# A change to a kernel

A Trainium2 kernel in Tile. Each change is traced through the code before it is run; then its result is given, and at the end why.

## The inputs

From the reference program:

~~~python
D_MODEL = 1024
BATCH = 1
SEQ = 512
DEPTH = 2
N_A_LAYERS = DEPTH // 2
N_B_LAYERS = DEPTH - N_A_LAYERS
DN_ALPHA = (2 * DEPTH) ** 0.25
DN_BETA = (8 * DEPTH) ** -0.25
SSD_EXPAND = 2
SSD_D_INNER = SSD_EXPAND * D_MODEL
SSD_HEAD_DIM = 64
SSD_N_HEADS = SSD_D_INNER // SSD_HEAD_DIM
SSD_N_GROUPS = 8
SSD_HEADS_PER_GROUP = SSD_N_HEADS // SSD_N_GROUPS
SSD_D_STATE = 128
SSD_CONV = 4
SSD_CHUNK = 128
SSD_GN = SSD_N_GROUPS * SSD_D_STATE
SSD_CONV_DIM = SSD_D_INNER + 2 * SSD_GN
SSD_IN_DIM = 2 * SSD_D_INNER + 2 * SSD_GN + SSD_N_HEADS
SSD_DT_MIN = 0.001
SSD_DT_MAX = 0.1
MLA_N_HEADS = D_MODEL // 128
MLA_Q_RANK = 384
MLA_KV_RANK = 256
MLA_NOPE = 128
MLA_ROPE = 64
MLA_V = 128
ROPE_THETA = 10000.0
Q_BLOCK = 128
MAX_POS_OFFSET = 1024
FFN_HIDDEN = 2816
FFN_CONV = 3
LN_EPS = 1e-5
RMS_EPS = 1e-6
kernel_name = 'yoco_ssd_mla_convffn_deepnorm'
~~~

The reference program's inputs, by name, type and shape:

~~~text
x: float32 [1, 512, 1024]
positions: int32 [1, 512]
ssd_in_proj: float32 [1, 1024, 6176]
ssd_conv_w: float32 [1, 4, 4096]
ssd_conv_b: float32 [1, 4096]
ssd_dt_bias: float32 [1, 32]
ssd_A_log: float32 [1, 32]
ssd_D: float32 [1, 32]
ssd_norm_g: float32 [1, 2048]
ssd_out_proj: float32 [1, 2048, 1024]
kv_down_proj: float32 [1024, 320]
kv_norm_g: float32 [256]
kv_up_k: float32 [256, 1024]
kv_up_v: float32 [256, 1024]
q_down_proj: float32 [1, 1024, 384]
q_norm_g: float32 [1, 384]
q_up_proj: float32 [1, 384, 1536]
attn_out_proj: float32 [1, 1024, 1024]
ffn_up: float32 [2, 1024, 5632]
ffn_conv_w: float32 [2, 3, 5632]
ffn_conv_b: float32 [2, 5632]
ffn_down: float32 [2, 2816, 1024]
ln_mix_g: float32 [2, 1024]
ln_mix_b: float32 [2, 1024]
ln_ffn_g: float32 [2, 1024]
ln_ffn_b: float32 [2, 1024]
~~~

## The kernel

This version passes the check below. Parts that the changes do not touch are left out, as marked.

~~~python
from contextlib import ExitStack
import numpy as np
import concourse.bass as bass
import concourse.tile as tile
from concourse import mybir
from concourse.masks import make_identity
F32 = mybir.dt.float32
F32R = mybir.dt.float32r
BF16 = mybir.dt.bfloat16
I32 = mybir.dt.int32
AF = mybir.ActivationFunctionType
ALU = mybir.AluOpType
AX = mybir.AxisListType
PSUM = bass.MemoryType.PSUM
P = 128
SEQ = 512
NT = SEQ // P
DM = 1024
KT = DM // P
HID = 2816
HT = HID // P
ALPHA = 4.0 ** 0.25
LN_EPS = 1e-5
RMS_EPS = 1e-6
class WStream:
    def __init__(self, k, items, nb, nst, la):
        self.k, self.items, self.nb, self.nst, self.la = k, items, nb, nst, la
        self.loaded = 0
        self.split = 0
        self.done = 0
        self.st = {}
        self.w = {}
    def _load(self):
        i = self.loaded
        src, f = self.items[i]
        t = self.k.wst.tile([P, 1024], F32, name="wst")
        dst = t[:, :f]
        if len(src.shape) == 3:
            dst = dst.rearrange("p (a n) -> p a n", a=src.shape[1])
        self.k.nc.sync.dma_start(dst, src)
        self.st[i] = t
        self.loaded += 1
    def _split(self, nst=None):
# ... lines 44 to 49 left out
        h = self.k.wh.tile([P, 1024], F32R, name="wh")
        l = self.k.wl.tile([P, 1024], F32R, name="wl")
# ... lines 52 to 54 left out
        self.split += 1
        while self.loaded < min(len(self.items), self.split + (self.nst if nst is None else nst)):
            self._load()
    def ahead(self, i, la=None):
        lim = min(len(self.items), i + (self.la if la is None else la) + 1, self.done + self.nb)
        while self.split < lim:
            self._split()
    def get(self, i, la=None):
        self.ahead(i, la)
        assert self.split > i, (i, self.split, self.done)
        return self.w[i]
    def retire(self, i):
        assert i == self.done
        del self.w[i]
        self.done += 1
class K:
    def __init__(self, tc, ctx, nb=6, nst=3, la=4):
# ... lines 72 to 74 left out
        pool = lambda n, b, **kw: ctx.enter_context(tc.tile_pool(name=n, bufs=b, **kw))
# ... lines 76 to 84 left out
        self.warm = self.const.tile([P, P], F32, name="warm")
        nc.vector.memset(self.warm, 1.0)
        self.ident = self.const.tile([P, P], F32, name="ident")
        make_identity(nc, self.ident)
        self.mhalf = self.small.tile([P, 1], F32, name="mhalf")
        nc.gpsimd.memset(self.mhalf, -0.5)
        self.h = self.hp.tile([P, NT, DM], F32, name="h")
        self.pend = []
        self.st = {}
    def new_ht(self):
        self.htt = self.htp.tile([P, KT, 2, SEQ], F32R, name="ht")
        self.ht = [self.htt[:, k] for k in range(KT)]
        return self.ht
    def bank(self):
        return self.ps.tile([P, 512], F32, name="ps")
    def mm_a(self, out, w, xts, ts, c0=None, m=P, first=True, last=True):
        nc = self.nc
        wh, wl = w
        nk = len(xts)
        for p, (w, x) in enumerate(((wh, 0), (wl, 0), (wh, 1))):
            for k in range(nk):
                nc.tensor.matmul(out, w[:, k, :], xts[k][:, x, ts], start=first and p == 0 and k == 0,
                                 stop=last and p == 2 and k == nk - 1, skip_group_check=True)
    def mm_b(self, out, xt, tsl, wh, wl, start, stop):
        nc = self.nc
        nc.tensor.matmul(out, xt[:, 0, tsl], wh, start=start, stop=False, skip_group_check=True)
        nc.tensor.matmul(out, xt[:, 0, tsl], wl, start=False, stop=False, skip_group_check=True)
        nc.tensor.matmul(out, xt[:, 1, tsl], wh, start=False, stop=stop, skip_group_check=True)
    def load_ln(self, gb):
        nc = self.nc
        t = self.lnp.tile([P, 2, DM], F32, name="lngb")
        nc.sync.dma_start(t, gb.rearrange("(o a) d -> o a d", o=1).broadcast_to([P, 2, DM]))
        self.gb = t
    def add_mix(self, i, hf, ps, scale, last=False):
        hs = self.h[:, i, hf * 512:(hf + 1) * 512]
        kw = {}
        if last:
            if i not in self.st:
                self.st[i] = self.small.tile([P, 6], F32, name="lnst", bufs=4)
            kw["accum_out"] = self.st[i][:, hf:hf + 1]
        a, b = (hs, ps) if isinstance(scale, float) else (ps, hs)
        self.nc.vector.scalar_tensor_tensor(hs, a, scale, b, op0=ALU.mult, op1=ALU.add, **kw)
    def ln_apply(self, i):
# ... lines 128 to 132 left out
        junk = self.junk[0].tile([P, DM], BF16, name="lnjunk", tag=self.junk[1])
# ... lines 134 to 142 left out
    def ln_last(self, i, bs, out):
# ... lines 144 to 146 left out
        t = self.small.tile([P, 6], F32, name="lnlast")
        c, qa, qb, sb, nmu, sa = (t[:, j:j + 1] for j in range(6))
        d, q, v, e, rstd = (s[:, j:j + 1] for j in range(1, 6))
        junk = self.junk[0].tile([P, DM], BF16, name="lnjunk", tag=self.junk[1])
# ... lines 151 to 169 left out
    def transpose_h(self, i):
        nc = self.nc
        ts = slice(i * P, (i + 1) * P)
        for q in range(2):
            b = self.bank()
            for j in range(4):
                k = q * 4 + j
                nc.tensor.transpose(b[:, j * P:(j + 1) * P], self.h[:, i, k * P:(k + 1) * P], self.ident)
            bv = b.rearrange("p (k t) -> p k t", k=4)
            hi = self.htt[:, q * 4:(q + 1) * 4, 0, ts]
            nc.scalar.copy(hi, bv)
            nc.vector.tensor_tensor(self.htt[:, q * 4:(q + 1) * 4, 1, ts], bv, hi, op=ALU.subtract)
    def flush(self):
        for f in self.pend:
            f()
        self.pend = []
# ... lines 186 to 198 left out
def conv3_silu_gate(k, pools, bg, bv, cw, c, gt):
# ... lines 200 to 202 left out
    for b, ch in ((bg, c), (bv, c + HT)):
        a = fw.tile([P, SEQ], F32, name="acc")
# ... lines 205 to 213 left out
def ffn(k, ws, base, cwp, gb, la=2, out=None, mid=None):
    nc, tc = k.nc, k.tc
    with ExitStack() as c:
        pool = lambda n, b: c.enter_context(tc.tile_pool(name=n, bufs=b))
        pools = {"fw": pool("fw", 4), "gt": pool("gt", 12), "cw": pool("cw", 1)}
        k.junk = (pools["fw"], "acc")
        cw = pools["cw"].tile([P, 2 * HT, 4], F32, name="cw")
        nc.sync.dma_start(cw, cwp)
        k.load_ln(gb)
        n = base
        for r in range(2):
            gts = []
            def finish(ci, bg, bv):
                gt = pools["gt"].tile([P, 2, SEQ], F32R, name="gt")
                conv3_silu_gate(k, pools, bg, bv, cw, ci, gt)
                gts.append(gt)
            c0 = r * 11
            if k.pend:
                bs = [k.bank() for _ in range(4)]
                wv = lambda i, la=None: [x.rearrange("p (k m) -> p k m", k=KT) for x in ws.get(n + i, la)]
                for i in range(4):
                    if i == 3:
                        k.flush()
                    k.mm_a(bs[i][:, :256], wv(i, 3 - i), k.ht, slice(0, 256))
                for i in range(4):
                    k.mm_a(bs[i][:, 256:], wv(i), k.ht, slice(256, 512))
                    ws.retire(n + i)
                    if i % 2:
                        ws.ahead(n + i + 1)
                        finish(c0 + i // 2, bs[i - 1], bs[i])
                n += 4
                c0 += 2
            for ci in range(c0, r * 11 + 11):
                bg, bv = k.bank(), k.bank()
                ws.ahead(n + 1)
                for b, i in ((bg, n), (bv, n + 1)):
                    w = [x.rearrange("p (k m) -> p k m", k=KT) for x in ws.get(i)]
                    k.mm_a(b, w, k.ht, slice(0, 512))
                    ws.retire(i)
                n += 2
                ws.ahead(n)
                finish(ci, bg, bv)
            if mid and not r:
                mid()
            for hf in range(2):
                sl = slice(hf * 512, (hf + 1) * 512)
                final = r == 1 and hf == 1
                if not final:
                    bs = [k.bank() for _ in range(NT)]
                    for j in range(0, 11, 2):
                        m = min(2, 11 - j)
                        wh, wl = ws.get(n)
                        for jj in range(m):
                            for i in range(NT):
                                k.mm_b(bs[i], gts[j + jj], slice(i * P, (i + 1) * P), wh[:, jj * 512:(jj + 1) * 512],
                                       wl[:, jj * 512:(jj + 1) * 512], j + jj == 0, j + jj == 10)
                        ws.retire(n)
                        n += 1
                    ws.ahead(n)
                    for i in range(NT):
                        k.add_mix(i, hf, bs[i], ALPHA if r == 0 else 1.0, r == 1)
                else:
                    if out is None:
                        k.new_ht()
                    def piece(i, b, c0, c1, retire):
                        for jc in range(6):
                            wh, wl = ws.get(n + jc)
                            for jj in range(2 if jc < 5 else 1):
                                j = jc * 2 + jj
                                o = slice(jj * 512 + c0, jj * 512 + c1)
                                k.mm_b(b, gts[j], slice(i * P, (i + 1) * P), wh[:, o], wl[:, o], j == 0, j == 10)
                            if retire:
                                ws.retire(n + jc)
                    for i in range(NT):
                        if out is not None and i == NT - 1:
                            bs = [k.bank(), k.bank()]
                            for e in range(2):
                                piece(i, bs[e][:, :256], e * 256, e * 256 + 256, e == 1)
                            k.ln_last(i, [v[:, :256] for v in bs], out[i * P:(i + 1) * P, :])
                            continue
                        b = k.bank()
                        piece(i, b, 0, 512, i == NT - 1)
                        if i == NT - 1:
                            ws.ahead(n + 6, la)
                        k.add_mix(i, hf, b, 1.0, True)
                        if out is None and i:
                            k.transpose_h(i - 1)
                        k.ln_apply(i)
                        if out is not None:
                            for f in range(2):
                                fs = slice(f * 512, (f + 1) * 512)
                                nc.sync.dma_start(out[i * P:(i + 1) * P, fs], k.h[:, i, fs])
                    n += 6
    if out is None:
        k.pend = [lambda: k.transpose_h(NT - 1)]
    return n
NH, HD, NG, HPG, NS = 32, 64, 8, 4, 128
GC = HPG * HD
ZW = GC + NH
ZDT = ((0, 3), (3, 5), (5, 8))
XT = ((0, 1), (1, 2), (2, 3), (3, 5), (5, 7), (7, 8))
OUT_AT = {2: 0, 3: 1, 4: 2, 5: 3, 7: 4}
WARM = 9
LAG = [18, 13, 6, 10, 8, 13]
DRAM = bass.MemoryType.DRAM
def ssd_items(xbc, zdt, zw, ow):
    it = []
    for a, b in ZDT:
        it.append((zdt[:, a:b, :], (b - a) * ZW))
    for g in range(NG):
        for t in (16 + g, 24 + g, 2 * g, 2 * g + 1):
            it.append((xbc[t], 1024))
        it += [(zw[j], 1024) for j in (2 * g + 1, 2 * g + 2) if 2 < j + 1 <= 2 * NG]
        if g in OUT_AT:
            it += [(ow[r * P:(r + 1) * P, :], 1024) for r in (2 * OUT_AT[g], 2 * OUT_AT[g] + 1)]
    it += [(ow[r * P:(r + 1) * P, :], 1024) for r in range(2 * NG - 6, 2 * NG)]
    return it
def ssd(k, ws, base, xT, x, cwp, hv, ngp, gb):
    nc, tc = k.nc, k.tc
    with ExitStack() as cx:
        pool = lambda n, b, **kw: cx.enter_context(tc.tile_pool(name=n, bufs=b, **kw))
        one = pool("s1", 1)
        cvp = pool("cv", 8)
        thp = pool("th", 2)
        k.junk = (thp, "th")
        ytp = pool("yt", 7)
        par = pool("s0", 1)
        drp = pool("drp", 1, space=DRAM)
        cw = par.tile([P, 32, 5], F32, name="cw4")
        rstd = par.tile([P, NG, NT], F32, name="rstd")
        ng = par.tile([P, 2, 16], F32, name="ng")
        hb = par.tile([P, 2, NH], F32, name="hb")
        ht = k.new_ht()
        tri = one.tile([P, P], F32, name="tri")
        nc.gpsimd.memset(tri, 1.0)
        nc.gpsimd.affine_select(tri, tri, pattern=[[1, P]], compare_op=ALU.is_ge, fill=0.0, base=0, channel_multiplier=-1)
        ones = one.tile([P, P], F32, name="ones")
        nc.gpsimd.memset(ones, 1.0)
        xv = xT.rearrange("(k p) n -> p k n", p=P)
        warm = k.bank()
        for _ in range(WARM):
            nc.tensor.matmul(warm[:, :P], k.warm, k.warm, start=True, stop=True)
        xs = {}
        w0 = k.wst.tile([P, 1024], F32, name="wst")
        ws.loaded = 1
        for a, e in XT:
            st = ytp.tile([P, 1024], F32, name="xst", tag="yT")
            nc.sync.dma_start(st[:, :(e - a) * 512].rearrange("p (k n) -> p k n", k=e - a), xv[:, a:e, :])
            for j in range(a, e):
                xs[j] = st[:, (j - a) * 512:(j - a + 1) * 512]
            if a < 3:
                nc.sync.dma_start(w0[:, a * ZW:e * ZW].rearrange("p (k m) -> p k m", k=1), ws.items[0][0][:, a:e, :])
            elif e < KT:
                ws._load()
            else:
                nc.sync.dma_start(hb, hv.rearrange("(o a) d -> o a d", o=1).broadcast_to([P, 2, NH]))
        nc.sync.dma_start(cw, cwp)
        nc.sync.dma_start(ng, ngp)
        G = {}
        n = [base]
        def bulk():
            b = k.bank()
            w = [v.rearrange("p (k m) -> p k m", k=KT) for v in ws.get(n[0])]
            k.mm_a(b, w, ht, slice(0, SEQ))
            ws.retire(n[0])
            n[0] += 1
            ws.ahead(n[0])
            return b
        def a_tile(ch):
            b = bulk()
            t = cvp.tile([P, SEQ], F32, name="cv")
            nc.scalar.activation(t, b, AF.Identity, bias=cw[:, ch, 4:5], scale=cw[:, ch, 3:4])
            for d in range(1, 4):
                nc.vector.scalar_tensor_tensor(t[:, d:], b[:, :SEQ - d], cw[:, ch, 3 - d:4 - d], t[:, d:], op0=ALU.mult, op1=ALU.add)
            th = thp.tile([P, SEQ], F32, name="th")
            nc.scalar.activation(th, t, AF.Tanh)
            nc.vector.scalar_tensor_tensor(t, th, 1.0, t, op0=ALU.add, op1=ALU.mult)
            return t
        D = {}
        def dt_part1(bs):
            W = NT * NH
            sc = cvp.tile([P, SEQ], F32, name="cv")
            t0, t1, t2, t3 = (sc[:, i * W:(i + 1) * W] for i in range(4))
            dt = one.tile([P, NT, NH], F32, name="dt")
            dta = one.tile([P, NT, NH], F32, name="dta")
            dtf = dt.rearrange("p c h -> p (c h)")
            hbb = hb.unsqueeze(2)
            for c in range(NT):
                nc.vector.tensor_tensor(t0[:, c * NH:(c + 1) * NH], bs[c][:, GC:ZW], hb[:, 0], op=ALU.add)
            nc.vector.scalar_tensor_tensor(t1, t0, -1.0, t0, op0=ALU.mult, op1=ALU.min)
            nc.scalar.activation(t1, t1, AF.Exp)
            nc.scalar.activation(hb[:, 1], hb[:, 1], AF.Exp)
            nc.vector.tensor_scalar(t2, t1, 2.0, None, op0=ALU.add)
            nc.vector.reciprocal(t2, t2)
            nc.vector.tensor_tensor(t1, t1, t2, op=ALU.mult)
            nc.vector.tensor_tensor(t2, t1, t1, op=ALU.mult)
            nc.vector.tensor_scalar(t3, t2, 2.0 / 17.0, None, op0=ALU.mult)
            for m in (15, 13, 11, 9, 7, 5, 3):
                nc.vector.scalar_tensor_tensor(t3, t3, 2.0 / m, t2, op0=ALU.add, op1=ALU.mult)
            nc.vector.scalar_tensor_tensor(t3, t3, 2.0, t1, op0=ALU.add, op1=ALU.mult)
            nc.vector.scalar_tensor_tensor(dtf, t0, 0.0, t3, op0=ALU.max, op1=ALU.add)
            nc.vector.scalar_tensor_tensor(dta, dt, -1.0, hbb[:, 1].broadcast_to([P, NT, NH]), op0=ALU.mult, op1=ALU.mult)
            D.update(dt=dt, dta=dta)
        def dt_part2():
            dta = D["dta"]
            W = NT * NH
            dtaf = dta.rearrange("p c h -> p (c h)")
            b1, b2 = k.bank(), k.bank()
            for c in range(NT):
                nc.tensor.matmul(b2[:NH, c * P:(c + 1) * P], dta[:, c, :], tri, start=True, stop=True)
            nc.tensor.matmul(b1[:, :W], tri, dtaf, start=True, stop=True)
            nc.tensor.matmul(b1[:, W:2 * W], ones, dtaf, start=True, stop=True)
            cT = cvp.tile([P, SEQ], F32, name="cv")
            nc.scalar.copy(cT[:NH, :], b2[:NH, :])
            cumd = drp.tile([NH, SEQ], F32, name="cumd")
            nc.sync.dma_start(cumd, cT[:NH, :])
            cum = one.tile([P, NT, NH], F32, name="cum")
            ecl = one.tile([P, NT, NH], F32, name="ecl")
            wend = one.tile([P, NT, NH], F32, name="wend")
            fl = lambda t: t.rearrange("p c h -> p (c h)")
            nc.scalar.copy(fl(cum), b1[:, :W])
            nc.vector.tensor_tensor(fl(wend), b1[:, W:2 * W], fl(cum), op=ALU.subtract)
            nc.scalar.activation(fl(ecl), b1[:, W:2 * W], AF.Exp)
            nc.scalar.activation(fl(wend), fl(wend), AF.Exp)
            nc.vector.tensor_tensor(fl(wend), fl(wend), fl(D["dt"]), op=ALU.mult)
            D.update(cum=cum, ecl=ecl, wend=wend, cumd=cumd)
        def bc(t, g, c0, c1, part=P):
            return t[:, c0:c1, g * HPG:(g + 1) * HPG].unsqueeze(3).broadcast_to([P, c1 - c0, HPG, HD])
        def v4(t, c):
            return t.rearrange("p (c k d) -> p c k d", c=c, k=HPG)
        def z_gate(z, b):
            nc.scalar.activation(z, b, AF.Tanh, scale=0.5)
            nc.vector.scalar_tensor_tensor(z, z, 1.0, b, op0=ALU.add, op1=ALU.mult)
        def chain(g):
            S = G[g]
            heads = [(t, e, 2 * t + e) for t in range(2) for e in range(2)]
            def s0():
                W = one.tile([P, HPG, SEQ], F32, name="W")
                S["W"] = W
                nc.sync.dma_start(W, D["cumd"][g * HPG:(g + 1) * HPG, :].unsqueeze(0).broadcast_to([P, HPG, SEQ]))
            def s1():
                bt, ct = S["B"], S["C"]
                b1, b2 = k.bank(), k.bank()
                for c in range(NT):
                    sl = slice(c * P, (c + 1) * P)
                    nc.tensor.matmul(b1[:, sl], bt[:, sl], ct[:, sl], start=True, stop=True)
                for c in range(NT - 1):
                    sl = slice(c * P, (c + 1) * P)
                    nc.tensor.transpose(b2[:, sl], bt[:, sl], k.ident)
                cbm = one.tile([P, NT, P], F32, name="cbm")
                nc.vector.tensor_tensor(cbm, b1.rearrange("p (c t) -> p c t", c=NT), tri.unsqueeze(1).broadcast_to([P, NT, P]), op=ALU.mult)
                bk = one.tile([P, 3 * P], F32, name="bk")
                nc.scalar.copy(bk, b2[:, :3 * P])
                S["bk"], S["cbm"] = bk, cbm
                W = S["W"]
                CE = S["CE"] = one.tile([P, HPG, SEQ - P], F32, name="CE")
                nc.scalar.activation(CE, W[:, :, P:], AF.Exp)
                nc.gpsimd.tensor_tensor(CE, CE, ct[:, P:].unsqueeze(1).broadcast_to([P, HPG, SEQ - P]), op=ALU.mult)
                for h in range(HPG):
                    for c in range(NT):
                        w = W[:, h, c * P:(c + 1) * P]
                        nc.scalar.activation(w, w, AF.Relu, bias=D["cum"][:, c, g * HPG + h:g * HPG + h + 1], scale=-1.0)
                nc.scalar.activation(W, W, AF.Exp, scale=-1.0)
            def s2():
                bb = [k.bank(), k.bank()]
                for c in range(NT):
                    for t in range(2):
                        o = (c % 2) * GC + t * P
                        nc.tensor.transpose(bb[c // 2][:, o:o + P], S["X"][t][:, c * P:(c + 1) * P], k.ident)
                xdt = one.tile([P, NT, GC], F32, name="xdt")
                wx = one.tile([P, NT - 1, GC], F32, name="wx")
                W = S["W"]
                nc.vector.tensor_tensor(W, W, S["cbm"].rearrange("p c t -> p (c t)").unsqueeze(1).broadcast_to([P, HPG, SEQ]), op=ALU.mult)
                for q in range(2):
                    src = v4(bb[q], 2)
                    c0 = 2 * q
                    f = lambda t, a, b: t[:, a:b].rearrange("p c (k d) -> p c k d", k=HPG)
                    nc.vector.tensor_tensor(f(xdt, c0, c0 + 2), src, bc(D["dt"], g, c0, c0 + 2), op=ALU.mult)
                    c1 = min(c0 + 2, 3)
                    nc.vector.tensor_tensor(f(wx, c0, c1), src[:, :c1 - c0], bc(D["wend"], g, c0, c1), op=ALU.mult)
                S.update(xdt=xdt, wx=wx)
            def s3():
                pa, pb = k.bank(), k.bank()
                for c in range(3):
                    o = (pa, pa, pb)[c][:, (c % 2) * GC:(c % 2 + 1) * GC]
                    nc.tensor.matmul(o, S["bk"][:, c * P:(c + 1) * P], S["wx"][:, c, :], start=True, stop=True)
                st = [one.tile([P, GC], F32, name=f"st{c}") for c in range(3)]
                nc.scalar.copy(st[0], pa[:, :GC])
                for c in (1, 2):
                    o = (pa, pa, pb)[c][:, (c % 2) * GC:(c % 2 + 1) * GC]
                    v = lambda t: t.rearrange("p (k d) -> p k d", k=HPG)
                    nc.vector.tensor_tensor(v(st[c]), v(st[c - 1]), bc(D["ecl"], g, c, c + 1)[:, 0], op=ALU.mult)
                    nc.vector.tensor_tensor(st[c], st[c], o, op=ALU.add)
                yb = [k.bank(), k.bank()]
                for c in range(NT):
                    for t, e, h in heads:
                        nc.tensor.matmul(yb[t][e * HD:(e + 1) * HD, c * P:(c + 1) * P], S["xdt"][:, c, h * HD:(h + 1) * HD],
                                         S["W"][:, h, c * P:(c + 1) * P], start=c == 0, stop=c == 0, skip_group_check=True)
                S.update(st=st, yb=yb)
            def s4():
                yb = S["yb"]
                for c in range(1, NT):
                    for t, e, h in heads:
                        nc.tensor.matmul(yb[t][e * HD:(e + 1) * HD, c * P:(c + 1) * P], S["st"][c - 1][:, h * HD:(h + 1) * HD],
                                         S["CE"][:, h, (c - 1) * P:c * P], start=False, stop=True, skip_group_check=True)
                q = [thp.tile([P, SEQ], F32, name="th") for _ in range(2)]
                for t in range(2):
                    j = 2 * g + t
                    y = S["X"][t]
                    nc.vector.scalar_tensor_tensor(y, y, ng[:, 1, j:j + 1], yb[t], op0=ALU.mult, op1=ALU.add)
                    nc.vector.scalar_tensor_tensor(y, y, 0.5, S["z"][t], op0=ALU.mult, op1=ALU.mult)
                    nc.scalar.activation(q[t], y, AF.Square)
                    yt = ytp.tile([P, 2, SEQ], F32R, name="yT")
                    sc = ng[:, 0, j:j + 1]
                    nc.scalar.activation(yt[:, 0, :], y, AF.Copy, scale=sc)
                    nc.vector.scalar_tensor_tensor(yt[:, 1, :], y, sc, yt[:, 0, :], op0=ALU.mult, op1=ALU.subtract)
                    S.setdefault("yT", []).append(yt)
                S["sq"] = one.tile([P, SEQ], F32, name="sq", tag="wx")
                nc.vector.tensor_tensor(S["sq"], q[0], q[1], op=ALU.add)
            def s5():
                b = k.bank()
                for c in range(NT):
                    nc.tensor.matmul(b[32 * c:32 * c + 32, :P], ones[:, :32], S["sq"][:, c * P:(c + 1) * P], start=True, stop=True)
                S["ss"] = one.tile([P, P], F32, name="ss")
                nc.scalar.copy(S["ss"], b[:, :P])
            def s6():
                b = k.bank()
                nc.tensor.transpose(b[:, :P], S["ss"], k.ident)
                rs = rstd[:, g]
                nc.vector.tensor_scalar(rs, b[:, 0:P:32], 1.0 / GC, LN_EPS, op0=ALU.mult, op1=ALU.add)
                nc.gpsimd.tensor_tensor(rs, rs, k.mhalf.broadcast_to([P, NT]), op=ALU.pow)
            S.update(s0=s0, s1=s1, s2=s2, s3=s3, s4=s4, s5=s5, s6=s6)
        T = [0.0]
        todo = []
        ran = {}
        def later(key, fn, t0, after):
            todo.append((key, fn, t0, after))
        def tick(dt_us):
            T[0] += dt_us
            again = True
            while again:
                again = False
                for e in list(todo):
                    key, fn, t0, after = e
                    if T[0] >= t0 and all(p in ran and T[0] >= ran[p] + d for p, d in after):
                        todo.remove(e)
                        fn()
                        ran[key] = T[0]
                        again = True
        def start_w(g):
            G[g]["s0"]()
            ran["w", g] = T[0]
        def z_tile(g, t):
            z = one.tile([P, SEQ], F32, name="zs", bufs=3)
            G[g].setdefault("z", []).append(z)
            z_gate(z, bulk())
            tick(5.2)
        def z_turn():
            zs = G[0]["z"] = [one.tile([P, SEQ], F32, name="zs", bufs=3) for _ in range(2)]
            for t in range(2):
                b = k.bank()
                for c in range(NT):
                    nc.tensor.transpose(b[:, c * P:(c + 1) * P], D["z0"][:, c, t * P:(t + 1) * P], k.ident)
                nc.scalar.copy(zs[t], b)
        def z_dt():
            zs = D["z0"] = one.tile([P, NT, GC], F32, name="z0", tag="CE")
            bs = [k.bank() for _ in range(NT)]
            c = -1
            h0, l0 = k.wh.tile([P, 1024], F32R, name="wh"), k.wl.tile([P, 1024], F32R, name="wl")
            ws.w[0] = h0, l0
            ws.split = 1
            for kk in range(KT):
                t = ht[kk]
                nc.scalar.copy(t[:, 0, :], xs[kk])
                nc.vector.tensor_tensor(t[:, 1, :], xs[kk], t[:, 0, :], op=ALU.subtract)
                if kk in [a for a, _ in ZDT]:
                    c += 1
                    if c:
                        ws._split()
                if not c:
                    o = slice(kk * ZW, (kk + 1) * ZW)
                    nc.scalar.copy(h0[:, o], w0[:, o])
                    nc.vector.tensor_tensor(l0[:, o], w0[:, o], h0[:, o], op=ALU.subtract)
                a, e = ZDT[c]
                wh, wl = (v[:, :(e - a) * ZW].rearrange("p (k m) -> p k m", k=e - a)[:, kk - a] for v in ws.w[n[0] + c])
                for p, (x_, w) in enumerate(((0, wh), (0, wl), (1, wh))):
                    for i in range(NT):
                        nc.tensor.matmul(bs[i][:, :ZW], t[:, x_, i * P:(i + 1) * P], w, start=kk == 0 and p == 0,
                                         stop=kk == KT - 1 and p == 2, skip_group_check=True)
                if kk == e - 1:
                    ws.retire(n[0] + c)
            n[0] += len(ZDT)
            dt_part1(bs)
            nc.vector.tensor_scalar(cw, cw, 0.5, None, op0=ALU.mult)
            ws.ahead(n[0])
            for i in range(NT):
                nc.scalar.activation(zs[:, i, :], bs[i][:, :GC], AF.Tanh, scale=0.5)
                nc.vector.scalar_tensor_tensor(zs[:, i, :], zs[:, i, :], 1.0, bs[i][:, :GC], op0=ALU.add, op1=ALU.mult)
        def yt(r):
            return G[r // 2]["yT"][r % 2]
        def out_part(g, i, stats=False, retire=None):
            w = [ws.get(n[0] + OFF[g] + j) for j in range(2)]
            for hf in range(2):
                b = k.bank()
                o = slice(hf * 512, (hf + 1) * 512)
                for j in range(2):
                    k.mm_b(b, G[g]["yT"][j], slice(i * P, (i + 1) * P), w[j][0][:, o], w[j][1][:, o], j == 0, j == 1)
                    if retire and hf == 1:
                        ws.retire(n[0] + OFF[g] + j)
                k.add_mix(i, hf, b, rstd[:, g, i:i + 1], stats)
        def out_block(g):
            OFF[g] = 0
            for i in range(NT):
                out_part(g, i, retire=i == NT - 1)
                if i == NT - 1:
                    n[0] += 2
                    ws.ahead(n[0])
                tick(2.6)
        OFF = {}
        for g in range(NG):
            G[g] = {}
            chain(g)
        for g in range(NG):
            S = G[g]
            if g == 0:
                z_dt()
            S["B"] = a_tile(16 + g)
            if g == 1:
                nc.sync.dma_start(k.h, x.rearrange("(i p) d -> p i d", p=P))
            if g == 2:
                for i in range(NT):
                    nc.scalar.mul(k.h[:, i, :], k.h[:, i, :], ALPHA)
            tick(5.2)
            S["C"] = a_tile(24 + g)
            def v1(g=g):
                if g:
                    G[g - 1]["s4"]()
                if g > 1:
                    G[g - 2]["s6"]()
                G[g]["s1"]()
            def v2(g=g):
                if g:
                    G[g - 1]["s5"]()
                G[g]["s2"]()
            def v3(g=g):
                if g == NG - 1:
                    G[g - 1]["s6"]()
                G[g]["s3"]()
                if g + 1 < NG:
                    start_w(g + 1)
            later((1, g), v1, T[0] + LAG[0], [(("w", g), 0.0)])
            if g == 0:
                def dt2():
                    dt_part2()
                    start_w(0)
                later("dt2", dt2, T[0] + LAG[5], [])
            tick(5.2)
            S["X"] = [a_tile(2 * g)]
            tick(5.2)
            S["X"].append(a_tile(2 * g + 1))
            if g == 0:
                z_turn()
            later((2, g), v2, T[0] + LAG[1], [((1, g), LAG[3])])
            later((3, g), v3, 0.0, [((2, g), LAG[2])])
            if g == NG - 1:
                later((4, g), S["s4"], 0.0, [((3, g), 5.0)])
                later((5, g), S["s5"], 0.0, [((4, g), LAG[4])])
                later((6, g), S["s6"], 0.0, [((5, g), 2.6)])
            tick(5.2)
            if g:
                z_tile(g, 1)
            if g + 1 < NG:
                z_tile(g + 1, 0)
            if g == NG - 1:
                k.load_ln(gb)
            if g in OUT_AT:
                out_block(OUT_AT[g])
        out_block(NG - 3)
        OFF.update({NG - 2: 0, NG - 1: 2})
        for i in range(2):
            out_part(NG - 2, i)
            tick(2.6)
        while todo:
            tick(1.0)
        k.new_ht()
        for i in range(NT):
            if i >= 2:
                out_part(NG - 2, i, retire=i == NT - 1)
            if i == NT - 1:
                k.transpose_h(1)
            out_part(NG - 1, i, stats=True, retire=i == NT - 1)
            if i == NT - 1:
                n[0] += 4
                ws.ahead(n[0], 2)
            if i == 2:
                k.transpose_h(0)
            k.ln_apply(i)
    k.pend = [lambda: k.transpose_h(NT - 2), lambda: k.transpose_h(NT - 1)]
    return n[0]
AH, QR, KVR, RD = 8, 384, 256, 64
SCALE = (128 + 64) ** -0.5
TWO_PI_HI = 6.28125
TWO_PI_MID = 0.0019340515136718750
TWO_PI_LO = 2.0 * np.pi - TWO_PI_HI - TWO_PI_MID
ROUND = 12582912.0
def mla_items(dw, vw, rw, hw, ow):
    it = [(dw[j], 1024) for j in range(4)] + [(dw[j][:, :768], 768) for j in (4, 5)]
    rv = rw.rearrange("(k p) n -> p k n", p=P)
    it += [(rv[:, 0:2, :], 1024), (rv[:, 2:3, :], 512)]
    vv = vw.rearrange("(k p) n -> p k n", p=P)
    it += [(vv[:, :, hf * 512:(hf + 1) * 512], 1024) for hf in range(2)]
    it += [(hw[h], 640) for h in range(AH)]
    it += [(ow[j * P:(j + 1) * P, :], 1024) for j in range(AH)]
    return it
def rope_tables(k, pos, freq):
    nc = k.nc
    c = k.const
    N = NT * 32
    pi = k.small.tile([P, NT], I32, name="posi")
    nc.sync.dma_start(pi, pos)
    fr = k.small.tile([P, 32], F32, name="freq")
    nc.sync.dma_start(fr, freq.broadcast_to([P, 32]))
    pf = k.small.tile([P, NT], F32, name="posf")
    nc.vector.tensor_copy(pf, pi)
    cs = c.tile([P, 2, NT, 32], F32, name="cossin")
    t = c.tile([P, 2, N], F32, name="ropet")
    a, m = t[:, 0], t[:, 1]
    v = lambda x: x.rearrange("p (c f) -> p c f", c=NT)
    nc.vector.tensor_tensor(v(a), pf.unsqueeze(2).broadcast_to([P, NT, 32]), fr.unsqueeze(1).broadcast_to([P, NT, 32]), op=ALU.mult)
    nc.vector.tensor_scalar(m, a, float(1.0 / (2.0 * np.pi)), ROUND, op0=ALU.mult, op1=ALU.add)
    nc.vector.tensor_scalar(m, m, ROUND, None, op0=ALU.subtract)
    for w in (TWO_PI_HI, TWO_PI_MID, TWO_PI_LO):
        nc.vector.scalar_tensor_tensor(a, m, -float(w), a, op0=ALU.mult, op1=ALU.add)
    lim = float(np.float32(3.1415925))
    sn = cs[:, 1].rearrange("p c f -> p (c f)")
    co = cs[:, 0].rearrange("p c f -> p (c f)")
    nc.vector.tensor_scalar(sn, a, lim, -lim, op0=ALU.min, op1=ALU.max)
    nc.vector.tensor_scalar(co, a, float(np.pi / 2), None, op0=ALU.add)
    nc.vector.tensor_scalar(m, co, float(np.pi), -2.0 * float(np.pi), op0=ALU.is_gt, op1=ALU.mult)
    nc.vector.tensor_tensor(co, co, m, op=ALU.add)
    nc.vector.tensor_scalar(co, co, lim, -lim, op0=ALU.min, op1=ALU.max)
    csf = cs.rearrange("p a c f -> p (a c f)")
    nc.scalar.activation(csf, csf, AF.Sin)
    k.cs = cs
def rope(k, dst, ps, i, nh, tmp):
    nc = k.nc
    cos = k.cs[:, 0, i, :].unsqueeze(1).broadcast_to([P, nh, 32])
    sin = k.cs[:, 1, i, :].unsqueeze(1).broadcast_to([P, nh, 32])
    x1, x2 = ps[:, :, 0:32], ps[:, :, 32:64]
    d1, d2 = dst[:, :, 0:32], dst[:, :, 32:64]
    t = tmp[:, :, 0:32]
    nc.vector.tensor_tensor(d1, x1, cos, op=ALU.mult)
    nc.vector.tensor_tensor(t, x2, sin, op=ALU.mult)
    nc.vector.tensor_tensor(d1, d1, t, op=ALU.subtract)
    nc.vector.tensor_tensor(d2, x2, cos, op=ALU.mult)
    nc.vector.tensor_tensor(t, x1, sin, op=ALU.mult)
    nc.vector.tensor_tensor(d2, d2, t, op=ALU.add)
def mla(k, ws, base, ngp, gb):
    nc, tc = k.nc, k.tc
    with ExitStack() as cx:
        pool = lambda n, b, **kw: cx.enter_context(tc.tile_pool(name=n, bufs=b, **kw))
        one = pool("a1", 1)
        otp = pool("ot", 7)
        two = pool("a2", 2)
        k.junk = (one, "E3")
        ng = one.tile([P, QR + KVR], F32, name="ang", tag="E3")
        nc.sync.dma_start(ng, ngp.broadcast_to([P, QR + KVR]))
        mi = k.const.tile([P, 2, P], F32R, name="cmask", tag="ropet")
        mask, identr = mi[:, 0], mi[:, 1]
        nc.vector.tensor_copy(identr, k.ident)
        m0 = one.tile([P, P], F32, name="cmask0", tag="E0")
# ... lines 785 to 788 left out
        cTt = one.tile([P, 5, 2, SEQ], F32R, name="cT")
        cT = [cTt[:, j] for j in range(5)]
        ka = one.tile([P, SEQ], F32R, name="ka")
        kb = one.tile([P, SEQ], F32R, name="kb")
        qr = one.tile([P, NT, AH * RD], F32, name="qr")
        n = [base]
        tok = {}
        def down(i):
# ... lines 797 to 807 left out
            for c, (j, o, kk, off, w) in enumerate(plan):
                wh, wl = ws.get(n[0] + j)
                last = o.shape[1] == QR and kk == 7 or o.shape[1] != QR and kk == 7
                k.mm_b(o, ht[kk], ts, wh[:, off:off + w], wl[:, off:off + w], kk == 0, last)
                if i == NT - 1 and (c == len(plan) - 1 or plan[c + 1][0] != j):
                    ws.retire(n[0] + j)
            if i == NT - 1:
                n[0] += 6
                ws.ahead(n[0])
            t = one.tile([P, 768], F32, name="ctok", tag=f"PT{i % 2}")
            ss = two.tile([P, 2, 2], F32, name="css")
# ... lines 819 to 826 left out
            tmp = one.tile([P, AH, 32], F32, name="rtmp", tag="E1")
# ... lines 828 to 843 left out
        V = {}
        voff = [2]
        def v_tile(i, hf, retire=False):
            b = k.bank()
            wh, wl = ws.get(n[0] + voff[0] + hf)
            for kk in range(2):
                k.mm_b(b, cT[3 + kk], slice(i * P, (i + 1) * P), wh[:, kk * 512:(kk + 1) * 512], wl[:, kk * 512:(kk + 1) * 512], kk == 0, kk == 1)
            if not V:
                V["t"] = k.htp.tile([P, KT, 2, SEQ], F32R, name="ht")
            v = V["t"][:, 2 * i + hf]
            nc.scalar.copy(v[:, 0], b)
            nc.vector.tensor_tensor(v[:, 1], b, v[:, 0], op=ALU.subtract)
            V[i, hf] = v
        def qr_tile(i):
            b = k.bank()
            w = [ws.get(n[0] + j) for j in range(2)]
            for kk in range(3):
                o = (kk % 2) * 512
                k.mm_b(b, cT[kk], slice(i * P, (i + 1) * P), w[kk // 2][0][:, o:o + 512], w[kk // 2][1][:, o:o + 512], kk == 0, kk == 2)
            tmp = one.tile([P, AH, 32], F32, name="rtmp", tag="E1")
            rope(k, qr[:, i].rearrange("p (h d) -> p h d", h=AH), b.rearrange("p (h d) -> p h d", h=AH), i, AH, tmp)
# ... lines 865 to 870 left out
        H = {}
        def qk(h, off=0):
            S = H.setdefault(h, {})
# ... lines 874 to 876 left out
            k.mm_a(bk, [v[:, 3:5] for v in w], cT[3:], slice(0, SEQ))
            if not off:
                ws.retire(n[0])
                n[0] += 1
                ws.ahead(n[0])
            for nm, b, sc in (("q", bq, SCALE), ("k", bk, 1.0)):
                t = one.tile([P, 2, SEQ], F32R, name=f"{nm}T")
# ... lines 884 to 886 left out
        def qk_rope(h):
            if h % 2 == 0:
                b = k.bank()
                for i in range(NT):
                    nc.tensor.transpose(b[:, i * P:(i + 1) * P], qr[:, i, h * RD:(h + 2) * RD], k.ident)
                for e in range(2):
                    t = one.tile([P, SEQ], F32R, name=f"qrT{e}")
                    s = b[e * RD:(e + 1) * RD, :]
                    nc.scalar.activation(t[:RD], s, AF.Copy, scale=SCALE)
                    nc.vector.scalar_tensor_tensor(t[RD:], s, SCALE, t[:RD], op0=ALU.mult, op1=ALU.subtract)
                    H.setdefault(h + e, {})["r"] = t
        def scores(h):
            S = H[h]
            S["E"] = []
            for i in range(NT):
                b = k.bank()
                L = (i + 1) * P
                qs = slice(i * P, L)
                o = b[:, :L]
                q, kk, r = S["q"], S["k"], S["r"]
                mm = lambda l, m, s, e: nc.tensor.matmul(o, l, m, start=s, stop=e, skip_group_check=True)
                mm(q[:, 0, qs], kk[:, 0, :L], True, False)
                mm(q[:, 0, qs], kk[:, 1, :L], False, False)
                mm(q[:, 1, qs], kk[:, 0, :L], False, False)
                mm(r[:, qs], ka[:, :L], False, False)
                mm(r[:, qs], kb[:, :L], False, False)
                nc.tensor.matmul(b[:, qs], identr, mask, start=False, stop=True, skip_group_check=True)
                m = two.tile([P, 4], F32, name="smx", bufs=4)
                nc.vector.tensor_reduce(m[:, 0:1], o, axis=AX.X, op=ALU.max, negate=True)
                e = one.tile([P, L], F32, name=f"E{i}")
                nc.scalar.activation(e, o, AF.Exp, bias=m[:, 0:1], accum_out=m[:, 1:2])
# ... lines 918 to 920 left out
        def ptrans(h):
            S = H[h]
            S["P"] = []
            for j in range(NT):
                b = k.bank()
                for i in range(j, NT):
                    nc.tensor.transpose(b[:, i * P:(i + 1) * P], S["E"][i][:, j * P:(j + 1) * P], k.ident)
                t = one.tile([P, 2, SEQ - j * P], F32R, name=f"PT{j}")
                nc.scalar.copy(t[:, 0], b[:, j * P:])
                nc.vector.tensor_tensor(t[:, 1], b[:, j * P:], t[:, 0], op=ALU.subtract)
                S["P"].append(t)
        def pv(h):
            S = H.pop(h)
            b = k.bank()
            vs = slice((h % 4) * P, (h % 4 + 1) * P)
            for j in range(NT):
                v, p = V[j, h // 4], S["P"][j]
                o = b[:, j * P:]
                mm = lambda l, m, s, e: nc.tensor.matmul(o, l, m, start=s, stop=e, skip_group_check=True)
                mm(v[:, 0, vs], p[:, 0], j == 0, False)
                mm(v[:, 0, vs], p[:, 1], False, False)
                mm(v[:, 1, vs], p[:, 0], False, j == NT - 1)
            t = otp.tile([P, 2, SEQ], F32R, name="oT")
# ... lines 944 to 947 left out
        def out_piece(k0, nk, i, scale, stats):
            w = [ws.get(n[0] + j) for j in range(nk)]
            bs = [k.bank(), k.bank()]
            for hf in range(2):
                for j in range(nk):
                    o = slice(hf * 512, (hf + 1) * 512)
                    k.mm_b(bs[hf], oT[k0 + j], slice(i * P, (i + 1) * P), w[j][0][:, o], w[j][1][:, o], j == 0, j == nk - 1)
                    if i == NT - 1 and hf == 1:
                        ws.retire(n[0] + j)
                if i == NT - 1 and hf == 1:
                    ws.ahead(n[0] + nk, 2)
                k.add_mix(i, hf, bs[hf], scale, stats)
# ... lines 960 to 985 left out
        for h in range(AH):
            if h + 1 < AH:
                qk(h + 1)
                qk_rope(h + 1)
            else:
                k.load_ln(gb)
                out_piece(0, 2, 0, ALPHA, False)
# ... lines 993 to 1001 left out
        for i in range(NT):
            out_piece(2, 6, i, 1.0, True)
            if i:
                k.transpose_h(i - 1)
# ... lines 1006 to 1008 left out
_INS = ['x', 'xT', 'pos', 'freq', 'xbc', 'zdt', 'zw', 'cw4', 'hv', 'sng', 'sow', 'dw', 'vw', 'rw', 'hw', 'aow', 'ang', 'up', 'down', 'cw3', 'gb']
_OUTS = [((SEQ, DM), 'float32')]
# ... lines 1011 to 1057 left out
def kernel(**inputs):
# ... lines 1059 to 1063 left out
    for name in _INS:
        v = np.ascontiguousarray(laid[name])
        arrays[f"in_{name}_dram"] = v
        args.append(nc.dram_tensor(f"in_{name}_dram", v.shape, mybir.dt.from_np(v.dtype), kind="ExternalInput").ap())
    for i, (shape, dtype) in enumerate(_OUTS):
        args.append(nc.dram_tensor(f"out_{i}_dram", shape, mybir.dt.from_np(np.dtype(dtype)), kind="ExternalOutput").ap())
# ... lines 1070 to 1074 left out
~~~

## The check

Each version is built for the chip and then run in the instruction-level simulator with its race detector on. The run must end, and the outputs must be finite and agree with the reference within bounds. A version can fail by a data race, a semaphore race, a deadlock, NaN or inf, wrong values, a read of memory that it has not written, or a refusal by the build. The simulator fills memory that was never written with NaN and refuses most reads of bytes that still belong to an earlier tile. Tile gives a tile its slot at its first write; tiles of one tag take their slots in the order in which the code first writes them, while other ready work may be reordered; a deadlock over slots is found when the kernel is built. The race detector takes semaphore waits and drains, with what follows from them, as order. Queue order serves between TensorE's matmuls and transposes, except in the row-tile case below; on another engine it does not order a compute instruction's write after an earlier compute instruction's read, whatever the distance. It also counts as data races, when nothing orders them, two engines on one PSUM bank and 32-partition quadrant, reads included; two matmuls from different row tiles of one tiling mode into one bank and quadrant; and two Pool instructions in which different Q7 cores both read or both write the same 16 partitions, the cores being counted from each operand's start partition. A wait on an engine's compute instruction covers its earlier compute instructions. Most reads of SBUF or PSUM bytes last written under another tensor's name are refused, padding included.

## Change 1, to the kernel above

~~~diff
--- before.py
+++ after.py
@@ -314,7 +314,7 @@
 XT = ((0, 1), (1, 2), (2, 3), (3, 5), (5, 7), (7, 8))
 OUT_AT = {2: 0, 3: 1, 4: 2, 5: 3, 7: 4}
 WARM = 9
-LAG = [18, 13, 6, 10, 8, 13]
+LAG = [18, 13, 6, 16, 8, 13]
 DRAM = bass.MemoryType.DRAM
 def ssd_items(xbc, zdt, zw, ow):
     it = []
~~~

### Trace

1. The diff has one hunk: `LAG[3]` goes from 10 to 16. It is read only in `later((2, g), v2, T[0] + LAG[1], [((1, g), LAG[3])])`, so it sets the earliest trace time of `v2` (`s5(g-1)`, `s2(g)`). Through `(3, g)` and `start_w(g + 1)` it also moves `v3`, the next `v1` and the calls inside them. No shape, tag or operand changes; only emission order does. It touches the order on banks `ps`, tags `zs`, `cv`, `W`, and on `rstd` and `yT`.

2. First trips. Ticks are 5.2, and 2.6 in `out_block`. g=0: `(1,0)` has t0 = 5.2+18 = 23.2 and `dt2` has 18.2. `dt2` runs at 20.8 and sets `w0`; `v1(0)` runs at 26.0. g=1: `v2(0)` needs 26+16 = 42.0, so it runs at 46.8 (with 10 it ran at 36.4). `v3(0)` needs 52.8 and runs at 57.2, followed in the same tick by `v1(1)` (t0 49.2), which emits `s4(0)`.

3. Can the late `s4(0)` starve `zs` (`bufs=3`) or the banks? `z_turn` takes two slots and `z_tile(1,0)` the third. `z_tile(1,1)` and `z_tile(2,0)` are now both emitted before `s4(0)`, each holding a bank until a slot frees. `s4(0)` frees them and needs from `s3(0)` only `pa, pb` and two `yb`: six banks in all if both z banks wait. The bank count is in `__init__`, left out; PSUM has 8 banks per partition by the Trainium skill's PSUM page. With 8 available no cycle forms here; the exact count is not printed.

4. Does `cv` (8) run short? Live around g=2: two X of g=0 until `s4(0)`, then B, C and two X of g=1; B and C of g=2 make eight. `s4(0)` and `s1(1)` are emitted at 57.2, before the g=2 tiles. This closes.

5. Are `yT` and `rstd` of each group emitted before the `out_part` that reads them? `s4(g-1)` and `s6(g-2)` sit in `v1(g)`; `s6(6)` alone sits in `v3(7)` by `if g == NG - 1: G[g - 1]["s6"]()`.
g=2: `v2(1)` needs 73.2, runs 78.0; `v3(1)` needs 84.0, runs 88.4, with `v1(2)` (t0 80.4) giving `s6(0)`. `out_block(0)` follows at 88.4, so it is in order, to 98.8.
g=3: `v2(2)` at 109.2, `v3(2)` at 119.6, `v1(3)` at 124.8; `out_block(1)` begins at 130.0, in order, to 140.4.

6. Middle and later trips. g=4: `v2(3)` needs 140.8, runs 145.6; `v3(3)` 156.0; `v1(4)` 166.4; `out_block(2)` from 171.6. g=5: `v2(4)` 187.2, `v3(4)` 197.6, `v1(5)` 208.0, `out_block(3)` from 213.2 to 223.6. g=6: `v2(5)` 228.8, `v3(5)` 239.2, `v1(6)` 249.6 (`s6(4)`), end 254.8. All in order.

7. g=7: `v2(6)` needs 265.6, runs 270.4. `v3(6)` needs 276.4, runs 280.8, and `v1(7)` (t0 278.0) runs in that tick with `s4(6)`, `s6(5)`, `s1(7)`. `out_block(4)` ends at 291.2 and `out_block(5)` ends at 301.6; both have their `rstd`. `v2(7)` needs 296.8 and runs at 299.0, so `(3,7)` needs 305.0.

8. After `out_block(NG - 3)`, T is 301.6. `for i in range(2): out_part(NG - 2, i)` emits group 6, i=0 at 301.6 and i=1 at 304.2. Only the next tick, 306.8, runs `v3(7)` and hence `s6(6)`. So `k.add_mix(i, hf, b, rstd[:, g, i:i + 1], stats)` reads `rstd[:, 6, 0]` and `[:, 6, 1]` before any write to those columns. `yT` for group 6 exists, so no Python lookup stops it.

9. Is the count consistent with the passing constant? With 10: `v1(7)` at 280.8, `v2(7)` needs 290.8 and runs 291.2, `v3(7)` needs 297.2 and runs 299.0, before 301.6. So `s6(6)` preceded the read there. Tile derives dependencies in traced order, so the later write becomes a write after the read and cannot feed it.

10. Could another write fill those columns? `rstd` is one tile of `par`, `bufs=1`; its only writes are `rs = rstd[:, g]` in each `s6`, four columns per group. None but that of `s6(6)`, emitted later, covers group 6. The bytes read are unwritten on every schedule.

11. Ranking: the certain fault is the read of the unwritten `rstd` columns by VectorE as a pointer scalar. NaN in `k.h` would be its consequence, since unwritten memory is filled with NaN; the cause, met first, is the read. Slot starvation is only possible and closed where checked. The forecast is a failure by reading never-written memory.

Verdict before the run: it reads memory that it has not written, or goes out of bounds (chance of passing: 3 in 100).

### Result

The version read memory that it had not written, or went out of bounds.

~~~text
RuntimeError: Attempt to read data for sbuf tensor rstd_112 (id: 11) accessed memory that's uninitialized
~~~

## Trying a fix

Step 8 found this fault: `rstd` in the message is the tile whose group 6 columns `out_part(NG - 2, i)` reads before `s6(6)`, inside `v3(7)`, is emitted. The repair must hold that loop until `(3, NG - 1)` has run, leaving `LAG[3]` at 16.

~~~diff
--- before.py
+++ after.py
@@ -691,4 +691,6 @@
         out_block(NG - 3)
         OFF.update({NG - 2: 0, NG - 1: 2})
+        while (3, NG - 1) not in ran:
+            tick(1.0)
         for i in range(2):
             out_part(NG - 2, i)
~~~

T goes from 301.6 to 305.6, where `v3(7)` emits `s6(6)` and `s3(7)`; only then does `out_part(NG - 2, 0)` read `rstd`. `s4(7)` follows at 310.8, after both early parts. Meanwhile the two `yb` banks stay held, but the parts' banks are freed by `add_mix`, whose inputs are all emitted, so no cycle forms. Earlier blocks keep their order, and the failing version already passed the build. A hidden race or deadlock in the altered tail is the remaining, small risk. Chance of passing: 92 in 100.

The patched version passed the check.

The pass confirms that holding the loop until `(3, NG - 1)` has run is enough; it does not test the clock counts, and the patched version was not run on a chip. The patch cures the fault and keeps `LAG[3]` at 16. It gives up emitting the two early group 6 parts ahead of `v3(7)`. Calling `s6(6)` in `v2(7)`, after `s5(6)` and at 299.0, would be another place, untested.

## Why change 1 failed

The rule comes from the code: a group's `s6` must be emitted before the first `out_part` that reads its columns, since a write traced later cannot feed an earlier read. For group 6 nothing enforced this. The early loop stands at a fixed program position, while `v3(7)` follows the tick clock. Before the change only the arithmetic protected it: `v3(7)` ran at 299.0, one tick before the loop at 301.6.

A chip would be harmed: no write precedes the read in the traced order, so old bytes would scale the projection. Not run there.

The trace in hindsight. Step 8 decided it, on step 7's times, and both hold. Step 9 recounts the old constant correctly, and step 10 rightly leaves `s6` as the only writer. Step 3 left the bank count open, since it is in the omitted `__init__`; the result settles that no slot deadlock stopped the build, because the run reached a read of `rstd`. The patched version passed as well, so its altered tail brought none.

To carry over. When a lag or threshold that orders emission changes, replay the tick clock to the last group and check that each statistic's writer is emitted before its first reader, above all where the reader is placed by program position and not by the `later` list.
